# A change to a kernel

A Trainium2 kernel in raw Bass. Each change is traced through the code before it is run; then its result is given, and at the end why.

## The inputs

From the reference program:

~~~python
D_MODEL = 1024
BATCH = 1
SEQ = 512
DEPTH = 1
CHUNK = 64
LOOKBACK_CHUNKS = 8
Q_BLOCK = 128
HEAD_DIM = 64
N_HEADS_A = 8
N_HEADS_B = 8
WIDTH_A = N_HEADS_A * HEAD_DIM
WIDTH_B = N_HEADS_B * HEAD_DIM
REL_CLIP = 128
N_IN = 3 * WIDTH_A + 3 * WIDTH_B + N_HEADS_B + 2 * D_MODEL
_SPLITS = list(np.cumsum([WIDTH_A, WIDTH_A, WIDTH_A, WIDTH_B, WIDTH_B, WIDTH_B,
                          N_HEADS_B, D_MODEL])[:].astype(int))
N_EXPERTS = 64
TOP_K = 8
N_GROUPS = 8
TOPK_GROUPS = 4
EXPERT_FF = 256
SHARED_FF = 256
ROUTED_SCALE = 2.5
EXPERT_BLOCK = 256
EPS = 1e-6
NEG_INF = -1e30
kernel_name = "hybrid_chunked_fox_moe_adaln_trunk"
_drawn_inputs = setup_inputs
def setup_inputs(seed: int = 0) -> dict:
    key = jax.random.key(seed)
    ks = jax.random.split(key, 24)
    f32 = jnp.float32
    def nrm(k, shape, scale):
        return jax.random.normal(k, shape, f32) * scale
    L, D = DEPTH, D_MODEL
    return {
        "x": nrm(ks[0], (BATCH, SEQ, D), 1.0),
        "c": nrm(ks[1], (BATCH, D), 1.0),
        "ada_w": nrm(ks[2], (L, D, 6 * D), 0.5 * D ** -0.5),
        "ada_b": nrm(ks[3], (L, 6 * D), 0.02),
        "mix_norm_g": 1.0 + nrm(ks[4], (L, D), 0.05),
        "w_in": nrm(ks[5], (L, D, N_IN), D ** -0.5),
        "b_fgate": jax.random.uniform(ks[6], (L, N_HEADS_B), f32, 1.0, 4.0),
        "qn_a": 1.0 + nrm(ks[7], (L, HEAD_DIM), 0.05),
        "kn_a": 1.0 + nrm(ks[8], (L, HEAD_DIM), 0.05),
        "qn_b": 1.0 + nrm(ks[9], (L, HEAD_DIM), 0.05),
        "kn_b": 1.0 + nrm(ks[10], (L, HEAD_DIM), 0.05),
        "rel_bias": nrm(ks[11], (L, N_HEADS_A, 2 * REL_CLIP + 1), 0.5),
        "w_proj_a": nrm(ks[12], (L, WIDTH_A, D), WIDTH_A ** -0.5),
        "w_proj_b": nrm(ks[13], (L, WIDTH_B, D), WIDTH_B ** -0.5),
        "w_out": nrm(ks[14], (L, D, D), D ** -0.5),
        "ffn_norm_g": 1.0 + nrm(ks[15], (L, D), 0.05),
        "w_router": nrm(ks[16], (L, D, N_EXPERTS), D ** -0.5),
        "router_bias": nrm(ks[17], (L, N_EXPERTS), 0.01),
        "w_gate_e": nrm(ks[18], (L, N_EXPERTS, D, EXPERT_FF), D ** -0.5),
        "w_up_e": nrm(ks[19], (L, N_EXPERTS, D, EXPERT_FF), D ** -0.5),
        "w_down_e": nrm(ks[20], (L, N_EXPERTS, EXPERT_FF, D), EXPERT_FF ** -0.5),
        "w_gate_s": nrm(ks[21], (L, D, SHARED_FF), D ** -0.5),
        "w_up_s": nrm(ks[22], (L, D, SHARED_FF), D ** -0.5),
        "w_down_s": nrm(ks[23], (L, SHARED_FF, D), SHARED_FF ** -0.5),
    }
def setup_inputs(seed=0):
    import zlib
    import numpy as np
    out = dict(_drawn_inputs(seed))
    spreads = {}
    factors = {'mix_norm_g': 3.594,
     'qn_a': 7.682,
     'kn_a': 8.0,
     'qn_b': 7.954,
     'kn_b': 6.779,
     'rel_bias': 2.778}
    for name, (base, spread) in spreads.items():
        noise = np.random.default_rng([zlib.crc32(name.encode()), seed]).standard_normal(out[name].shape)
        drawn = base * np.exp(spread * noise) if base else spread * noise
        out[name] = __import__('jax').numpy.asarray(drawn.astype(out[name].dtype))
    for name, factor in factors.items():
        out[name] = (out[name] * factor).astype(out[name].dtype)
    return out
~~~

## The kernel

This version passes the check below. Parts that the changes do not touch are left out, as marked.

~~~python
import contextlib
import numpy as np
import concourse.bass as bass
from concourse import mybir
P = 128
D = 1024
S = 512
DH = 64
HA = 8
NH = 16
NT = S // P
KD = D // P
E = 64
NG = 8
TOPG = 4
TOPK = 8
# ... lines 17 to 26 left out
NBLK = 64 + 36
NEXT = NBLK - E
# ... lines 29 to 42 stand in the diff
    f = np.arange(P)[None, :]
    c[:, C_ID:C_ID + P] = p == f
    c[:, C_TEX:C_TEX + P] = p < f
    c[:, C_TIN:C_TIN + P] = p <= f
# ... lines 47 to 56 stand in the diff
    c[:, C_SC:C_SC + 3] = [EPS, DH * EPS, 1.0]
    c[:, C_NEG1:C_NEG1 + P] = -1.0
    causal = np.zeros((P, S), np.float32)
    causal[:, S - P:] = np.where(f > p, NEG, 0.0)
    etab = np.zeros((1, NBLK), np.int32)
    etab[0, :E] = np.arange(E)
    return c, causal, etab
def build(nc, a):
# ... lines 65 to 67 left out
    with st:
        def sb(name, shape, dt=f32):
            return st.enter_context(nc.sbuf_tensor(name, shape, dt))
# ... lines 71 to 77 stand in the diff
        MOD = sb("MOD", [P, 4, D])
        R_HT = sb("R_HT", [P, 4096])
        R_Z = sb("R_Z", [P, 12288])
        R_G = sb("R_G", [P, 8192])
        R_W = sb("R_W", [P, 8192])
        R_T = sb("R_T", [P, 4608])
        R_S = sb("R_S", [P, 3616])
        R_A = sb("R_A", [P, 1024])
        HT = R_HT[:, :].rearrange("p (k s) -> p k s", k=KD)
        Z = R_Z[:, :].rearrange("p (r t n) -> p r t n", r=3, t=NT)
        G = R_G[:, :].rearrange("p (r t n) -> p r t n", r=2, t=NT)
        WR = R_W[:, :].rearrange("p (b k n) -> p b k n", b=2, k=KD)
        AD = R_T[:, 0:4096].rearrange("p (b k n) -> p b k n", b=2, k=KD)
# ... lines 91 to 110 left out
        WSGU = R_W[:, 0:4096].rearrange("p (k n) -> p k n", k=KD)
        WSD = R_W[:, 4096:6144].rearrange("p (k n) -> p k n", k=2)
# ... lines 113 to 128 stand in the diff
        XG = R_G[:, 0:2048].rearrange("p (b n) -> p b n", b=2)
        XT = R_G[:, 2048:4096].rearrange("p (b k s) -> p b k s", b=2, k=KD)
        SIL = R_G[:, 4096:4608].rearrange("p (b n) -> p b n", b=2)
        AR = R_G[:, 4608:5120].rearrange("p (b n) -> p b n", b=2)
# ... lines 133 to 140 stand in the diff
        ssx = sb("ssx", [P, 12])
        QKG = sb("QKG", [P, 2, 2, DH])
# ... lines 143 to 155 left out
        ob = sb("ob", [E, 8])
        OH = sb("OH", [E, 3, NEXT])
        etab = sb("etab_sb", [1, NBLK], i32)
        nover = sb("nover", [1, 1], i32)
        slx = sb("slx", [P, 8, 3])
        slc = sb("slc", [P, NCOL])
        wres = R_A[:, 768:1024].rearrange("p (t e) -> p t e", t=NT)
        wxr = sb("wxr", [P, NT, NEXT])
        gidx = [sb(f"gidx{b}", [P, 1], i32) for b in range(2)]
        ridx = [sb(f"ridx{b}", [P, 1], i32) for b in range(2)]
        PS = st.enter_context(nc.psum_tensor("PS", [P, 8, 512], f32))
        ident = cst[:, C_ID:C_ID + P]
        ones = cst[:, C_ONE:C_ONE + P]
        s_cst, s_rows, s_gn, s_qkg, s_small, s_tab = map(sem, (
            "cst_loaded", "rows_loaded", "gain_loaded", "qk_gains_loaded", "small_loaded", "table_loaded"))
        s_x = [sem(f"x_loaded{t}") for t in range(NT)]
        s_af = [sem(f"first_ada_loaded{u}") for u in range(8)]
        s_rx = sem("x_reciprocals_ready")
        s_rowst, s_ada1, s_mcol, s_hm = map(sem, ("rows_turned", "first_ada_done", "mod_columns_ready", "h_ready"))
        s_modb, s_wf, s_ext, s_extw, s_t4, s_t4c = map(sem, (
            "mod_bias_loaded", "wf_loaded", "ext_built", "ext_written", "bias_tiles_loaded", "causal_loaded"))
        s_ada = [sem(f"ada_loaded{b}") for b in range(2)]
        s_w = [sem(f"w_in_loaded{b}") for b in range(2)]
        s_cact, s_acc, s_ones, s_madd, s_mod2 = map(sem, (
            "c_act_ready", "ada_sums_ready", "ada_spread", "mod_added", "mod2_ready"))
        s_ssx, s_hrow, s_xpose, s_ht = map(sem, ("x_root_ready", "h_row_ready", "h_transposed", "ht_ready"))
        s_f, s_e, s_lf, s_cum, s_cumr = map(sem, ("f_done", "softplus_part", "log_f_ready", "cum_done", "cum_ready"))
        s_proj, s_zfree, s_ss, s_root, s_norm = map(sem, (
            "proj_done", "proj_evacuated", "qk_squares_ready", "qk_roots_ready", "qk_normed"))
        s_t4m, s_stage, s_tb, s_tq, s_qkev, s_s, s_sred, s_nmx, s_exp = map(sem, (
            "bias_masked", "qk_staged", "bias_staged", "qk_transposed", "qkt_ready", "scores_done",
            "scores_taken", "negmax_ready", "probs_ready"))
        s_pt, s_ptd, s_pta, s_pv, s_y = map(sem, (
            "probs_transposed", "pt_ready_dve", "pt_ready_act", "pv_done", "y_ready"))
        s_yt, s_yted, s_ytea, s_wp, s_u, s_m, s_mt, s_mte, s_wo, s_o, s_x2 = map(sem, (
            "y_transposed", "yt_ready_dve", "yt_ready_act", "w_proj_loaded", "u_done", "m_ready",
            "m_transposed", "mt_ready", "w_out_loaded", "out_done", "x2_ready"))
        s_ss2, s_h2, s_h2t, s_h2te, s_ws, s_rt, s_sct, s_sc = map(sem, (
            "x2_root_ready", "h2_row_ready", "h2_transposed", "h2t_ready", "shared_loaded",
            "router_done", "router_scores_ready", "router_scores_turned"))
        s_hb = [sem(f"h2_written{b}") for b in range(2)]
        s_sgu, s_ssil, s_sact, s_sat, s_sate, s_sdn, s_sx = map(sem, (
            "shared_gu_done", "shared_silu_ready", "shared_act_ready", "shared_at_done",
            "shared_at_ready", "shared_down_done", "shared_added"))
        s_sel, s_pos, s_q1, s_ob, s_oend, s_oh1, s_tr, s_trd, s_xm, s_tabs = map(sem, (
            "selected", "positions_done", "slots_ready", "over_counts_ready", "over_ends_done",
            "over_onehot_ready", "tables_transposed", "tables_ready_t", "ext_tables_done", "tables_ready"))
        s_etab = sem("expert_table_loaded")
        s_rxc = sem("token_columns_ready")
        s_w12 = sem("weight_parts_added")
        s_xgi = sem("gather_buffers_set")
        s_wgu = [sem(f"gate_up_loaded{b}") for b in range(2)]
# ... lines 208 to 219 stand in the diff
        def need(eng, s, value):
            if isinstance(value, int) and value <= 0:
                return
            eng.wait_ge(s, value)
# ... lines 224 to 263 left out
        def bc(ap, shape):
            return ap.to_broadcast(shape)
        @block.sync
        def _(sp):
            for row, src in ((0, a["c"]), (8, a["mix_norm_g"]), (16, a["ada_b"][0:2 * D])):
                src = src.rearrange("o (k p) -> (o k) p", p=P) if row == 0 else src.rearrange("(k p) -> k p", p=P)
# ... lines 270 to 294 left out
            sp.dma_start(GN, a["ffn_norm_g"].rearrange("(o d) -> o d", o=1).to_broadcast([P, D])).then_inc(s_gn, 16)
# ... lines 296 to 316 left out
            sp.dma_start(WSGU[:, :, F:2 * F], a["w_up_s"].rearrange("(k p) n -> p k n", p=P)).then_inc(s_ws, 16)
            sp.dma_start(WSD, a["w_down_s"].rearrange("(k p) n -> p k n", p=P)).then_inc(s_ws, 16)
            for t in range(NT):
                sp.wait_ge(s_h2, t + 1)
                sp.dma_start(h2_dram[P * t:P * (t + 1), :], HROW[:, t % 2]).then_inc(s_hb[t % 2], 16)
            def load_expert(j, b, e):
                need(sp, s_gu, j - 1)
                sp.dma_start(WGU[b][:, :, 0:F], a["w_gate_e"][bass.ds(e, 1)].rearrange(
                    "o (k p) n -> p (o k) n", p=P)).then_inc(s_wgu[b], 16)
                sp.dma_start(WGU[b][:, :, F:2 * F], a["w_up_e"][bass.ds(e, 1)].rearrange(
                    "o (k p) n -> p (o k) n", p=P)).then_inc(s_wgu[b], 16)
                need(sp, s_dn, 2 * (j - 1))
                sp.dma_start(WDN[b], a["w_down_e"][bass.ds(e, 1)].rearrange(
                    "o (k p) n -> p (o k) n", p=P)).then_inc(s_wd[b], 16)
# ... lines 331 to 336 stand in the diff
            sp.wait_ge(s_tabs, 1)
            nblk = sp.value_load(nover[0:1, 0:1], min_val=0, max_val=31) + E
            def load_overflow(i, b):
# ... lines 340 to 357 stand in the diff
            pool.memset(extr[:, :], 0.0).then_inc(s_pch, 1)
            pool.wait_ge(s_tab, 16)
            pool.wait_ge(s_pch, 2)
            pool.tensor_copy(extr[:, 383:383 + 2 * REL], tabr[:, NTAB - 1:0:-1]).then_inc(s_ext, 1)
            pool.tensor_copy(extr[:, 0:383], bc(tabr[:, NTAB - 1:NTAB], [HA, 383])).then_inc(s_ext, 1)
            pool.wait_ge(s_ext, 2)
            pool.wait_ge(s_hm, 8)
            pool.dma_start(ext_dram, bc(extr[:, :].unsqueeze(1), [HA, P, EXT])).then_inc(s_extw, 16)
            pool.wait_ge(s_t4, 16)
            pool.memset(T4[0:DH, 0:HA, S - DH:S], NEG).then_inc(s_t4m, 1)
# ... lines 368 to 375 left out
            def stage(i, b, mixer):
# ... lines 377 to 379 left out
                pool.tensor_copy(QS[:, b, 0, :, 0:DH], Z[:, 0, :, bass.ds(h * DH, DH)]).then_inc(s_stage, 1)
                pool.tensor_copy(QS[:, b, 1, :, 0:DH], Z[:, 1, :, bass.ds(h * DH, DH)]).then_inc(s_stage, 1)
                pool.tensor_copy(QS[:, b, 0, :, DH:DH + 1], CUM[:, 0, :, bass.ds(h, 1)]).then_inc(s_stage, 1)
                pool.tensor_copy(QS[:, b, 1, :, DH + 1:DA], CUM[:, 1, :, bass.ds(h, 1)]).then_inc(s_stage, 1)
# ... lines 384 to 391 left out
                    stage(i, b, 0)
            with pool.Fori(HA // 2, NH // 2) as i:
# ... lines 394 to 401 stand in the diff
            pool.memset(XG[:, 1, :], 0.0).then_inc(s_xgi, 1)
            pool.wait_ge(s_xgi, 2)
            pool.wait_ge(s_hb[0], 32)
            pool.wait_ge(s_hb[1], 32)
            def gather(j, b):
                pool.wait_ge(s_sl, SLN * (j + 1))
                need(pool, s_xt, j - 1)
                settle(pool)
                pool.indirect_dma_start(
# ... lines 411 to 441 stand in the diff
            act.wait_ge(s_rowst, 1)
            act.activation(cact[:, :], PS[:, 5, 0:KD], ACT.Silu).then_inc(s_cact, 1)
            act.activation(gcol[:, :, :], PS[:, 5, KD:4 * KD].rearrange("p (r k) -> p r k", r=3), ACT.Copy)\
# ... lines 445 to 458 left out
            act.dma_start(etab[:, :], a["etab"]).then_inc(s_etab, 16)
            act.wait_ge(s_rx, 1)
            def x_row(t):
                if t >= 2:
                    act.wait_ge(s_xpose, 2 * t - 2)
                act.activation(HROW[:, t % 2], X[:, t, :], ACT.Copy, scale=ssx[:, 8 + t:9 + t]).then_inc(s_hrow, 1)
# ... lines 465 to 507 left out
            def exps(h, b):
                act.wait_ge(s_nmx, h + 1)
                need(act, s_y, h - 1)
                for i in range(NT):
                    at = P * (i * (i + 1) // 2)
# ... lines 513 to 538 left out
            for t in range(NT):
                act.wait_ge(s_yt, 2 * t + 2)
                act.activation(YT[:, 4:8, P * t:P * t + P],
                               PS[:, 5 + 2 * (t % 2), :].rearrange("p (k s) -> p k s", k=4), ACT.Copy).then_inc(s_ytea, 1)
            for n in range(8):
                t = n // 2
                act.wait_ge(s_mt, n + 1)
                act.activation(MT[:, 4 * (n % 2):4 * (n % 2) + 4, P * t:P * t + P],
                               PS[:, 4 + n % 4, :].rearrange("p (k s) -> p k s", k=4), ACT.Copy).then_inc(s_mte, 1)
            def take_h2t(t):
                for n in range(2 * t, 2 * t + 2):
                    act.wait_ge(s_h2t, n + 1)
                    act.activation(H2T[:, 4 * (n % 2):4 * (n % 2) + 4, P * t:P * t + P],
                                   PS[:, 4 + n % 4, :].rearrange("p (k s) -> p k s", k=4), ACT.Copy).then_inc(s_h2te, 1)
            for t in range(NT):
                act.wait_ge(s_x2, 2 * t + 2)
                link(act.activation(G[:, 0, t, :], X[:, t, :], ACT.Square, accum_out=ssx[:, t:t + 1]))
                act.activation(ssx[:, 4 + t:5 + t], ssx[:, t:t + 1], ACT.Sqrt, scale=1.0 / D,
                               bias=cst[:, C_SC:C_SC + 1]).then_inc(s_ss2, 1)
# ... lines 558 to 563 left out
                act.wait_ge(s_hb[b], 32)
            for t in range(NT):
                act.wait_ge(s_sgu, t + 1)
                act.activation(SILS[:, t, :], PS[:, t, 0:F], ACT.Silu).then_inc(s_ssil, 1)
            for t in range(NT):
                act.wait_ge(s_sat, t + 1)
                need(act, s_sdn, 2 * (t - 1))
                act.activation(AT[:, t % 2], PS[:, 6, 0:F].rearrange("p (k s) -> p k s", k=2), ACT.Copy)\
                    .then_inc(s_sate, 1)
            def take_xt(j, b):
                act.wait_ge(s_xt, j + 1)
                need(act, s_gu, j - 1)
                act.activation(XT[:, b, 4:8, :], PS[:, 5, :].rearrange("p (k s) -> p k s", k=4), ACT.Copy)\
                    .then_inc(s_xta, 1)
            def silu(j, b):
                act.wait_ge(s_gu, j + 1)
                need(act, s_act, j - 1)
                act.activation(SIL[:, b, :], PS[:, b, 0:F], ACT.Silu).then_inc(s_silu, 1)
            def take_at(j, b):
                act.wait_ge(s_at, j + 1)
# ... lines 584 to 594 stand in the diff
            act.wait_ge(s_tabs, 1)
            nblk = act.value_load(nover[0:1, 0:1], min_val=0, max_val=31) + E
            def step(i, b, more):
                j = 2 * i + b
                take_at(j, b)
# ... lines 600 to 606 stand in the diff
            pair(0)
            with act.Fori(1, PAIRS - 1) as i:
# ... lines 609 to 615 left out
        def _(dve):
            link = Chain(dve, s_dch)
            def ada_sum(u):
                src = AF[u] if u < 8 else AD[:, u % 2]
# ... lines 620 to 702 left out
            def take_scores(h, b):
                dve.wait_ge(s_tb, h + 1)
                need(dve, s_pt, 4 * (h - 1))
                for g, tiles in enumerate(((0, 2), (1,), (3,))):
                    dve.wait_ge(s_s, 3 * h + g + 1)
                    settle(dve)
                    for n, i in enumerate(tiles):
                        w, at = P * (i + 1), P * (i * (i + 1) // 2)
                        src = P if i == 2 else 0
                        ins = dve.tensor_tensor_reduce(
                            out=PB[:, b, at:at + w], in0=PS[:, g, src:src + w], in1=TB[:, b, S - w:S],
                            scale=1.0, scalar=-3e38, op0=ALU.add, op1=ALU.max, accum_out=mx[:, b, 0, i:i + 1])
# ... lines 715 to 717 left out
            def take_pt(h, i):
                dve.wait_ge(s_pt, 4 * h + i + 1)
                at = P * (i * (i + 1) // 2)
# ... lines 721 to 752 left out
            for n in range(8):
                t, cols = n // 2, slice(512 * (n % 2), 512 * (n % 2) + 512)
# ... lines 755 to 767 left out
            for n in range(8):
                t, cols = n // 2, slice(512 * (n % 2), 512 * (n % 2) + 512)
# ... lines 770 to 801 left out
            dve.tensor_scalar(SEL, RP, -2e38, None, ALU.is_lt).then_inc(s_sel, 1)
            dve.wait_ge(s_sel, 1)
            link(dve.tensor_tensor(WT, SC, SEL, ALU.mult))
            link(dve.tensor_reduce(ws[:, 0, :], WT, AX.X, ALU.add))
# ... lines 806 to 827 stand in the diff
                link(dve.tensor_copy(RX[:, lo:hi, :, W_2], left))
                link(dve.tensor_tensor(left, left, RX[:, lo:hi, :, W_2], ALU.subtract))
                link(dve.tensor_copy(RX[:, lo:hi, :, W_3], left))
            split(0, E, WT.rearrange(perm), wres.rearrange(perm))
            def shared_act(t):
                dve.wait_ge(s_ssil, t + 1)
# ... lines 834 to 856 stand in the diff
            dve.wait_ge(s_etab, 16)
            link(dve.tensor_copy(nover[:, :], PS[0:1, 4, 468:469]))
            dve.tensor_copy(etab[:, E:NBLK], PS[0:1, 4, 432:468]).then_inc(s_tabs, 1)
            def shared_add(t):
                for n in range(2 * t, 2 * t + 2):
                    cols = slice(512 * (n % 2), 512 * (n % 2) + 512)
                    dve.wait_ge(s_sdn, n + 1)
                    link(dve.tensor_tensor(G[:, 1, 3, cols], PS[:, 2 + n % 2, :], MOD[:, 3, cols], ALU.mult))
                    link(dve.tensor_tensor(X[:, t, cols], X[:, t, cols], G[:, 1, 3, cols], ALU.add))
                    dve.sem_inc(s_sx, 1)
            def onehot(j, b):
                need(dve, s_ohd, j - 1)
                dve.tensor_tensor(AH[:, b], bc(cst[:, C_SLOT:C_SLOT + P].unsqueeze(1), [P, NT, P]),
                                  bc(PM[:, bass.ds(j, 1), :].rearrange("p o t -> p (o t)").unsqueeze(2), [P, NT, P]),
                                  ALU.is_equal).then_inc(s_ah, 1)
            def slots(j, b):
                def col(c):
                    return slx[:, bass.ds(j % 8, 1), c:c + 1].rearrange("p o c -> p (o c)")
                dve.wait_ge(s_ohd, j + 1)
# ... lines 876 to 882 stand in the diff
                dve.tensor_tensor(col(2), col(0), slc[:, W_3:W_3 + 1], ALU.add).then_inc(s_sl, 1)
                dve.scalar_tensor_tensor(gidx[b][:, :], slc[:, T_HI:T_HI + 1], NOTOK, slc[:, T_LO:T_LO + 1],
                                         ALU.add, ALU.add).then_inc(s_sl, 1)
            def take_xt(j, b):
                dve.wait_ge(s_xt, j + 1)
                need(dve, s_gu, j - 1)
                dve.tensor_copy(XT[:, b, 0:4, :], PS[:, 4, :].rearrange("p (k s) -> p k s", k=4)).then_inc(s_xtd, 1)
            def mul(j, b):
                dve.wait_ge(s_silu, j + 1)
                need(dve, s_at, j - 1)
                dve.tensor_tensor(AR[:, b, :], SIL[:, b, :], PS[:, b, F:2 * F], ALU.mult).then_inc(s_act, 1)
            def take_o(i, j, b):
                need(dve, s_scat[b], 16 * i)
# ... lines 896 to 905 stand in the diff
            nblk = dve.value_load(nover[0:1, 0:1], min_val=0, max_val=31) + E
            onehot(0, 0)
            onehot(1, 1)
            shared_add(0)
            slots(0, 0)
            onehot(2, 0)
            slots(1, 1)
            onehot(3, 1)
            shared_add(1)
            shared_add(2)
            take_xt(0, 0)
            shared_add(3)
            take_xt(1, 1)
            slots(2, 0)
            slots(3, 1)
            mul(0, 0)
            def step(i, b, more):
                j = 2 * i + b
                onehot(j + 4, b)
                with more(dve, j + 1):
                    mul(j + 1, 1 - b)
                take_xt(j + 2, b)
# ... lines 928 to 935 left out
            def if_block(eng, j):
                return eng.If(j < nblk)
# ... lines 938 to 950 stand in the diff
            def spread(us):
                for u in us:
                    ins = mm(PS[:, 4 + (u % 4) // 2, HC * (u % 2):HC * (u % 2) + HC], ones, ACC[:, u % 4],
# ... lines 954 to 967 left out
            def ada_by_feature(u):
# ... lines 969 to 973 left out
                for half in range(2):
                    out, cols = PS[:, 4, 2 * u + half:2 * u + half + 1], slice(P * half, P * half + P)
# ... lines 976 to 1028 left out
            def scores(h, b):
                pe.wait_ge(s_qkev, 2 * h + 2)
                for g, tiles in enumerate(((0, 2), (1,), (3,))):
                    need(pe, s_sred, 3 * h - 2 + g)
                    for i in tiles:
                        at = P if i == 2 else 0
# ... lines 1035 to 1037 left out
            def turn_p(h, b, i):
                at = P * (i * (i + 1) // 2)
# ... lines 1040 to 1047 left out
            def pv(h, i):
                at = P * (i * (i + 1) // 2)
# ... lines 1050 to 1140 left out
            def shared_gate_up(t):
                need(pe, s_x2, 5 + t)
                for k in range(KD):
                    ins = mm(PS[:, t, :], H2T[:, k, P * t:P * t + P], WSGU[:, k, :], start=k == 0, stop=k == KD - 1)
                ins.then_inc(s_sgu, 1)
# ... lines 1146 to 1161 left out
            for t in range(NT):
                for j in range(t + 1):
                    mm(PS[:, 4, E * t:E * t + E], cst[:, C_TEX:C_TEX + P] if j == t else ones, SEL[:, j, :],
                       start=j == 0, stop=j == t)
# ... lines 1166 to 1179 stand in the diff
                for k in range(2):
                    ins = pe.transpose(PS[:, 6, P * k:P * k + P], ACTS[:, t, P * k:P * k + P], ident)
                ins.then_inc(s_sat, 1)
            def shared_down(t):
                pe.wait_ge(s_sate, t + 1)
                for half in range(2):
                    need(pe, s_sx, 2 * t + half - 1)
                    for k in range(2):
# ... lines 1188 to 1204 stand in the diff
                pe.wait_ge(s_ah, j + 1)
                need(pe, s_sl, SLN * j)
                for t in range(NT):
                    ins = mm(PS[:, 7, 0:NCOL], AH[:, b, t, :], RX[:, bass.ds(j, 1), t, :].rearrange("p o c -> p (o c)"),
                             start=t == 0, stop=t == NT - 1)
                ins.then_inc(s_ohd, 1)
            def turn_x(i, j, b):
                pe.wait_ge(s_gat[b], 16 * (i + 1))
                need(pe, s_xtd, j)
                need(pe, s_xta, j)
                for half in range(2):
                    for k in range(4):
                        ins = pe.transpose(PS[:, 4 + half, P * k:P * k + P],
                                           XG[:, b, 512 * half + P * k:512 * half + P * k + P], ident)
                ins.then_inc(s_xt, 1)
            def gate_up(i, j, b):
                pe.wait_ge(s_xtd, j + 1)
                pe.wait_ge(s_xta, j + 1)
                pe.wait_ge(s_wgu[b], 32 * (i + 1))
                need(pe, s_act, j - 1)
                for k in range(KD):
                    ins = mm(PS[:, b, :], XT[:, b, k, :], WGU[b][:, k, :], start=k == 0, stop=k == KD - 1)
                ins.then_inc(s_gu, 1)
            def turn_act(j, b):
                pe.wait_ge(s_act, j + 1)
# ... lines 1230 to 1232 left out
                ins.then_inc(s_at, 1)
            def down(i, j, b):
# ... lines 1235 to 1241 stand in the diff
                    ins.then_inc(s_dn, 1)
            pe.wait_ge(s_sact, 4)
            shared_turn(1)
            shared_down(0)
            pe.wait_ge(s_tabs, 1)
            slot_rows(0, 0)
            slot_rows(1, 1)
            shared_turn(2)
            shared_down(1)
            shared_turn(3)
            shared_down(2)
            turn_x(0, 0, 0)
            shared_down(3)
            turn_x(0, 1, 1)
            slot_rows(2, 0)
            slot_rows(3, 1)
            gate_up(0, 0, 0)
            pe.wait_ge(s_sx, 8)
            nblk = pe.value_load(nover[0:1, 0:1], min_val=0, max_val=31) + E
            def step(i, b, more):
                j = 2 * i + b
                with more(pe, j + 1):
                    gate_up(i + b, j + 1, 1 - b)
                turn_act(j, b)
                turn_x(i + 1, j + 2, b)
                slot_rows(j + 4, b)
                down(i, j, b)
            def pair(i):
                for b in range(2):
                    step(i, b, always)
            pair(0)
# ... lines 1273 to 1299 left out
~~~

## The check

Each version is built for the chip and then run in the instruction-level simulator with its race detector on. The run must end, and the outputs must be finite and agree with the reference within bounds. A version can fail by a data race, a semaphore race, a deadlock, NaN or inf, wrong values, a read of memory that it has not written, or a refusal by the build. The simulator fills memory that was never written with NaN and refuses most reads of bytes that still belong to an earlier tile. The race detector takes semaphore waits and drains, with what follows from them, as order. Queue order serves between TensorE's matmuls and transposes, except in the row-tile case below; on another engine it does not order a compute instruction's write after an earlier compute instruction's read, whatever the distance. It also counts as data races, when nothing orders them, two engines on one PSUM bank and 32-partition quadrant, reads included; two matmuls from different row tiles of one tiling mode into one bank and quadrant; and two Pool instructions in which different Q7 cores both read or both write the same 16 partitions, the cores being counted from each operand's start partition. A wait on an engine's compute instruction covers its earlier compute instructions. Most reads of SBUF or PSUM bytes last written under another tensor's name are refused, padding included.

## Change 1, to the kernel above

~~~diff
--- before.py
+++ after.py
@@ -29,14 +29,12 @@
 PAIRS = E // 2
 OVER_GROUPS, OVER_PAIRS = 4, 4
 NEG = -1e30
-NOROW = 8192.0
 NOTOK = 1024.0
-T_HI, T_LO, R_HI, R_LO, W_1, W_2, W_3, NCOL = range(8)
+T_HI, T_LO, W_1, W_2, W_3, NCOL = range(6)
 SLN = 4
 C_ID, C_TEX, C_TIN, C_ONE, C_SLOT = 0, 128, 256, 384, 512
-C_TOKG, C_TOKR, C_M, C_E, C_LOW, C_SC, C_NEG1 = 640, 644, 648, 684, 685, 749, 757
-C_TOK3 = 757 + 128
-C_N = C_TOK3 + 12
+C_TOK2, C_M, C_E, C_LOW, C_SC, C_NEG1 = 640, 648, 684, 685, 749, 757
+C_N = 757 + 128
 def constants():
     c = np.zeros((P, C_N), np.float32)
     p = np.arange(P)[:, None]
@@ -47,10 +45,8 @@
     c[:, C_ONE:C_ONE + P] = 1.0
     c[:, C_SLOT:C_SLOT + P] = f + 1
     token = p + P * np.arange(NT)[None]
-    c[:, C_TOKR:C_TOKR + NT] = token % 8 * TOPK
-    c[:, C_TOK3 + T_HI:C_TOK3 + 12:3] = token // 8 * 8 - NOTOK
-    c[:, C_TOK3 + T_LO:C_TOK3 + 12:3] = token % 8
-    c[:, C_TOK3 + R_HI:C_TOK3 + 12:3] = token // 8 * 8 * TOPK - NOROW
+    c[:, C_TOK2 + T_HI:C_TOK2 + 8:2] = token // 8 * 8 - NOTOK
+    c[:, C_TOK2 + T_LO:C_TOK2 + 8:2] = token % 8
     c[:, C_M:C_M + NEXT] = np.arange(NEXT)[None]
     c[:, C_E:C_E + 1] = p
     c[:, C_LOW:C_LOW + 64] = (np.arange(8)[None, :] < np.arange(8)[:, None]).reshape(1, 64)
@@ -71,7 +67,6 @@
         def sem(name):
             return st.enter_context(nc.semaphore(name))
         h2_dram = nc.dram_tensor("h2_rows", (S, D), f32).ap()
-        routed_dram = nc.dram_tensor("routed_rows", (S * TOPK, D), f32).ap()
         ext_dram = nc.dram_tensor("bias_rows", (HA, P, EXT), f32).ap()
         cst = sb("cst", [P, C_N])
         X = sb("X", [P, NT, D])
@@ -113,16 +108,16 @@
         WRT = R_W[:, 6144:6656].rearrange("p (k n) -> p k n", k=KD)
         SILS = R_S[:, 1024:2048].rearrange("p (t n) -> p t n", t=NT)
         ACTS = R_S[:, 2048:3072].rearrange("p (t n) -> p t n", t=NT)
-        RX = R_HT[:, 0:1400].bitcast(bf16).rearrange("p (j t c) -> p j t c", j=NBLK, t=NT)
+        RX = R_HT[:, 0:1000].bitcast(bf16).rearrange("p (j t c) -> p j t c", j=NBLK, t=NT)
         PM = R_HT[:, 1400:1800].rearrange("p (j t) -> p j t", j=NBLK)
         def tab(at):
             return R_HT[:, at:at + 256].rearrange("p (t e) -> p t e", t=NT)
-        SC, BI, MB, RP, SEL, WT, Q1, RV = (tab(1800 + 256 * n) for n in range(8))
+        SC, BI, MB, RP, SEL, WT, Q1 = (tab(1800 + 256 * n) for n in range(7))
         M8 = R_A[:, 512:768].rearrange("p (g v) -> p g v", g=32)
         GT = R_HT[:, 3336:3592].rearrange("p (t g u) -> p t g u", t=NT, g=NG)
         GE = R_HT[:, 3592:3848].rearrange("p (t g u) -> p t g u", t=NT, g=NG)
         SCT = R_A[0:E, 0:512]
-        Q1T, WTT, RVT = R_A[0:E, 0:512], R_A[0:E, 512:1024], R_S[0:E, 3072:3584]
+        Q1T, WTT = R_A[0:E, 0:512], R_A[0:E, 512:1024]
         WX = R_Z[:, :].rearrange("p (b n) -> p b n", b=2)
         WGU = [WX[:, b, 0:4096].rearrange("p (k n) -> p k n", k=KD) for b in range(2)]
         WDN = [WX[:, b, 4096:6144].rearrange("p (k n) -> p k n", k=2) for b in range(2)]
@@ -133,8 +128,6 @@
         AT = R_G[:, 5120:5632].rearrange("p (b k s) -> p b k s", b=2, k=2)
         OB = R_G[:, 5632:7680].rearrange("p (b n) -> p b n", b=2)
         AH = R_S[:, 0:512].bitcast(bf16).rearrange("p (b t s) -> p b t s", b=2, t=NT)
-        FB = [R_W[:, 0:4096], R_W[:, 4096:8192], R_Z[:, 0:4096], R_Z[:, 4096:8192], R_Z[:, 8192:12288],
-              R_G[:, 0:4096], R_G[:, 4096:8192], R_W[:, 0:4096]]
         cact = sb("cact", [P, KD])
         gcol = sb("gcol", [P, 3, KD])
         mcol = sb("mcol", [P, 2, KD])
@@ -208,12 +201,11 @@
         s_wd = [sem(f"down_loaded{b}") for b in range(2)]
         s_gat = [sem(f"gathered{b}") for b in range(2)]
         s_scat = [sem(f"scattered{b}") for b in range(2)]
-        s_ah, s_ohd, s_sl, s_xt, s_xtd, s_xta, s_gu, s_silu, s_act, s_at, s_ate, s_dn, s_oed, s_oea, s_ri = map(sem, (
+        s_ah, s_ohd, s_sl, s_xt, s_xtd, s_xta, s_gu, s_silu, s_act, s_at, s_ate, s_dn, s_oe, s_ri = map(sem, (
             "onehot_ready", "slots_done", "slot_rows_ready", "x_transposed", "xt_ready_dve",
             "xt_ready_act", "gu_done", "silu_ready", "act_ready", "act_transposed", "at_ready",
-            "down_done", "o_ready_dve", "o_ready_act", "row_index_ready"))
-        s_routed, s_fin, s_out = map(sem, ("all_scattered", "out_ready", "out_written"))
-        s_fb = [sem(f"final_loaded{n}") for n in range(8)]
+            "down_done", "o_ready", "row_index_ready"))
+        s_out = sem("residual_written")
         s_idle = sem("idle")
         s_dch, s_ach, s_pch = map(sem, ("dve_chain", "act_chain", "pool_chain"))
         block = st.enter_context(nc.Block())
@@ -331,6 +323,9 @@
             sp.wait_ge(s_o, 8)
             load_expert(0, 0, 0)
             load_expert(1, 1, 1)
+            for t in range(NT):
+                sp.wait_ge(s_sx, 2 * t + 2)
+                sp.dma_start(a["out"][P * t:P * (t + 1), :], X[:, t, :]).then_inc(s_out, 16)
             with sp.Fori(1, PAIRS) as i:
                 for b in range(2):
                     load_expert(2 * i + b, b, 2 * i + b)
@@ -340,18 +335,6 @@
                 e = sp.value_load(etab[0:1, bass.ds(2 * i + b, 1)], min_val=0, max_val=E - 1)
                 load_expert(2 * i + b, b, e)
             overflow_blocks(sp, nblk, load_overflow)
-            sp.wait_ge(s_routed, 1)
-            for n in range(2 * NT):
-                t, cols = n // 2, slice(512 * (n % 2), 512 * (n % 2) + 512)
-                if n == 7:
-                    sp.wait_ge(s_fin, 1)
-                sp.dma_start(FB[n].rearrange("p (k d) -> p k d", k=TOPK), routed_dram[
-                    P * TOPK * t:P * TOPK * (t + 1), cols].rearrange("(p k) d -> p k d", k=TOPK)).then_inc(s_fb[n], 16)
-            for n in range(2 * NT):
-                t, cols = n // 2, slice(512 * (n % 2), 512 * (n % 2) + 512)
-                sp.wait_ge(s_fin, n + 1)
-                sp.dma_start(a["out"][P * t:P * (t + 1), cols], X[:, t, cols]).then_inc(s_out, 16)
-            sp.wait_ge(s_out, 16 * 2 * NT)
         @block.gpsimd
         def _(pool):
             pool.memset(CUM[:, :, :, 0:HA], 0.0).then_inc(s_pch, 1)
@@ -394,8 +377,8 @@
                 for b in range(2):
                     stage(i, b, 1)
             pool.wait_ge(s_o, 8)
-            pool.tensor_copy(RX[:, :, :, 0:3], bc(cst[:, C_TOK3:C_TOK3 + 12].rearrange(
-                "p (t c) -> p t c", t=NT).unsqueeze(1), [P, NBLK, NT, 3])).then_inc(s_rxc, 1)
+            pool.tensor_copy(RX[:, :, :, 0:2], bc(cst[:, C_TOK2:C_TOK2 + 8].rearrange(
+                "p (t c) -> p t c", t=NT).unsqueeze(1), [P, NBLK, NT, 2])).then_inc(s_rxc, 1)
             pool.wait_ge(s_mt, 8)
             pool.wait_ge(s_ss2, 4)
             pool.memset(XG[:, 0, :], 0.0).then_inc(s_xgi, 1)
@@ -411,31 +394,35 @@
                     out=XG[:, b, :], out_offset=None, in_=h2_dram,
                     in_offset=bass.IndirectOffsetOnAxis(ap=gidx[b][:, 0:1], axis=0),
                     bounds_check=S - 1, oob_is_err=False).then_inc(s_gat[b], 16)
-            def scatter(j, b):
-                pool.wait_ge(s_oed, j + 1)
-                pool.wait_ge(s_oea, j + 1)
+            def scatter(i, b):
+                j = 2 * i + b
+                pool.wait_ge(s_oe, 2 * j + 2)
                 pool.wait_ge(s_ri, j + 1)
+                need(pool, s_scat[1 - b], 16 * (i + b))
                 settle(pool)
                 pool.indirect_dma_start(
-                    out=routed_dram, out_offset=bass.IndirectOffsetOnAxis(ap=ridx[b][:, 0:1], axis=0),
-                    in_=OB[:, b, :], in_offset=None,
-                    bounds_check=S * TOPK - 1, oob_is_err=False).then_inc(s_scat[b], 16)
+                    out=a["out"], out_offset=bass.IndirectOffsetOnAxis(ap=ridx[b][:, 0:1], axis=0),
+                    in_=OB[:, b, :], in_offset=None, compute_op=ALU.add,
+                    bounds_check=S - 1, oob_is_err=False).then_inc(s_scat[b], 16)
             for j in range(4):
                 gather(j, j % 2)
             nblk = pool.value_load(nover[0:1, 0:1], min_val=0, max_val=31) + E
-            with pool.Fori(0, PAIRS) as i:
+            pool.wait_ge(s_out, 16 * NT)
+            def move_pair(i):
                 for b in range(2):
-                    scatter(2 * i + b, b)
+                    scatter(i, b)
                     gather(2 * i + b + 4, b)
+            move_pair(0)
+            with pool.Fori(1, PAIRS) as i:
+                move_pair(i)
             def move_overflow(i, b):
-                scatter(2 * i + b, b)
+                scatter(i, b)
                 gather(2 * i + b + 4, b)
             overflow_blocks(pool, nblk, move_overflow)
             for b in range(2):
                 pool.wait_ge(s_scat[b], 16 * ((nblk + (1 - b)) // 2))
             for b in range(2):
                 pool.wait_ge(s_gat[b], 16 * ((nblk + (1 - b)) // 2) + 32)
-            pool.sem_inc(s_routed, 1)
         @block.scalar
         def _(act):
             link = Chain(act, s_ach)
@@ -584,11 +571,6 @@
                 need(act, s_dn, 2 * (j - 1))
                 act.activation(AT[:, b], PS[:, 6, 0:F].rearrange("p (k s) -> p k s", k=2), ACT.Copy)\
                     .then_inc(s_ate, 1)
-            def take_o(i, j, b):
-                act.wait_ge(s_dn, 2 * j + 2)
-                need(act, s_scat[b], 16 * i)
-                act.activation(OB[:, b, 512:1024], PS[:, 3, :], ACT.Copy,
-                               scale=slx[:, bass.ds(j % 8, 1), 2:3].rearrange("p o c -> p (o c)")).then_inc(s_oea, 1)
             take_xt(0, 0)
             take_xt(1, 1)
             silu(0, 0)
@@ -600,7 +582,6 @@
                 with more(act, j + 1):
                     silu(j + 1, 1 - b)
                 take_xt(j + 2, b)
-                take_o(i, j, b)
             def pair(i):
                 for b in range(2):
                     step(i, b, always)
@@ -806,22 +787,29 @@
             link(dve.reciprocal(ws[:, 1, :], ws[:, 0, :]))
             link(dve.tensor_tensor(WT, WT, bc(ws[:, 1, :].unsqueeze(2), [P, NT, E]), ALU.mult))
             link(dve.tensor_scalar(WT, WT, ROUTED_SCALE, None, ALU.mult))
-            for t in range(NT):
-                link(dve.tensor_tensor_scan(RV[:, t, :], cst[:, C_ONE:C_ONE + E], SEL[:, t, :], 0.0, ALU.mult, ALU.add))
-            link(dve.tensor_tensor(RV, RV, SEL, ALU.subtract))
-            link(dve.tensor_tensor(RV, RV, bc(cst[:, C_TOKR:C_TOKR + NT].unsqueeze(2), [P, NT, E]), ALU.add))
             dve.wait_ge(s_pos, 1)
-            link(dve.scalar_tensor_tensor(Q1, PS[:, 4, 0:256].rearrange("p (t e) -> p t e", t=NT), 1.0, SEL,
-                                          ALU.add, ALU.mult))
-            dve.sem_inc(s_q1, 1)
             link(dve.tensor_scalar(ob[:, 0:1], PS[0:E, 4, 256:257], float(P) + 0.5, None, ALU.is_gt))
             link(dve.tensor_scalar(ob[:, 1:2], PS[0:E, 4, 256:257], 2.0 * P + 0.5, None, ALU.is_gt))
             link(dve.tensor_scalar(ob[:, 2:3], PS[0:E, 4, 256:257], 3.0 * P + 0.5, None, ALU.is_gt))
             link(dve.tensor_tensor(ob[:, 3:4], ob[:, 0:1], ob[:, 1:2], ALU.add))
             dve.tensor_tensor(ob[:, 3:4], ob[:, 3:4], ob[:, 2:3], ALU.add).then_inc(s_ob, 1)
+            link(dve.scalar_tensor_tensor(Q1, PS[:, 4, 0:256].rearrange("p (t e) -> p t e", t=NT), 1.0, SEL,
+                                          ALU.add, ALU.mult))
+            dve.sem_inc(s_q1, 1)
+            dve.wait_ge(s_oend, 1)
+            m36 = cst[0:E, C_M:C_M + NEXT]
+            link(dve.tensor_copy(ob[:, 4:5], PS[0:E, 4, 0:1]))
+            link(dve.tensor_tensor(ob[:, 5:6], ob[:, 4:5], ob[:, 3:4], ALU.subtract))
+            link(dve.tensor_scalar(OH[:, 0, :], m36, ob[:, 5:6], None, ALU.is_ge))
+            link(dve.scalar_tensor_tensor(OH[:, 0, :], m36, ob[:, 4:5], OH[:, 0, :], ALU.is_lt, ALU.mult))
+            link(dve.tensor_scalar(OH[:, 1, :], m36, ob[:, 5:6], 1.0, ALU.subtract, ALU.add))
+            dve.scalar_tensor_tensor(OH[:, 1, :], OH[:, 1, :], float(P), OH[:, 0, :], ALU.mult, ALU.mult)\
+                .then_inc(s_oh1, 1)
+            for n, (dst, bank) in enumerate(((Q1T, 5), (WTT, 6))):
+                dve.wait_ge(s_tr, n + 1)
+                dve.tensor_copy(dst, PS[0:E, bank, :]).then_inc(s_trd, 1)
             perm = "p t e -> p e t"
             link(dve.tensor_copy(PM[:, 0:E, :], Q1.rearrange(perm)))
-            link(dve.tensor_copy(RX[:, 0:E, :, R_LO], RV.rearrange(perm)))
             def split(lo, hi, w, left):
                 link(dve.tensor_copy(RX[:, lo:hi, :, W_1], w))
                 link(dve.tensor_tensor(left, w, RX[:, lo:hi, :, W_1], ALU.subtract))
@@ -834,23 +822,10 @@
                 dve.tensor_tensor(ACTS[:, t, :], SILS[:, t, :], PS[:, t, F:2 * F], ALU.mult).then_inc(s_sact, 1)
             shared_act(0)
             shared_act(1)
-            dve.wait_ge(s_oend, 1)
-            m36 = cst[0:E, C_M:C_M + NEXT]
-            link(dve.tensor_copy(ob[:, 4:5], PS[0:E, 4, 0:1]))
-            link(dve.tensor_tensor(ob[:, 5:6], ob[:, 4:5], ob[:, 3:4], ALU.subtract))
-            link(dve.tensor_scalar(OH[:, 0, :], m36, ob[:, 5:6], None, ALU.is_ge))
-            link(dve.scalar_tensor_tensor(OH[:, 0, :], m36, ob[:, 4:5], OH[:, 0, :], ALU.is_lt, ALU.mult))
-            link(dve.tensor_scalar(OH[:, 1, :], m36, ob[:, 5:6], 1.0, ALU.subtract, ALU.add))
-            dve.scalar_tensor_tensor(OH[:, 1, :], OH[:, 1, :], float(P), OH[:, 0, :], ALU.mult, ALU.mult)\
-                .then_inc(s_oh1, 1)
-            for n, (dst, bank) in enumerate(((Q1T, 5), (WTT, 6), (RVT, 7))):
-                dve.wait_ge(s_tr, n + 1)
-                dve.tensor_copy(dst, PS[0:E, bank, :]).then_inc(s_trd, 1)
             shared_act(2)
             shared_act(3)
             dve.wait_ge(s_xm, 1)
-            for col, dst in enumerate((PM[:, E:NBLK, :], wxr[:, :, :].rearrange("p t m -> p m t"),
-                                       RX[:, E:NBLK, :, R_LO])):
+            for col, dst in enumerate((PM[:, E:NBLK, :], wxr[:, :, :].rearrange("p t m -> p m t"))):
                 link(dve.tensor_copy(dst, PS[:, 4, 144 * col:144 * (col + 1)].rearrange("p (t m) -> p m t", t=NT)))
             split(E, NBLK, wxr[:, :, :].rearrange("p t m -> p m t"), wxr[:, :, :].rearrange("p t m -> p m t"))
             dve.wait_ge(s_rxc, 1)
@@ -876,7 +851,7 @@
                 need(dve, s_xt, j - 1)
                 dve.tensor_copy(slc[:, :], PS[:, 7, 0:NCOL]).then_inc(s_sl, 1)
                 dve.wait_ge(s_sl, SLN * j + 1)
-                dve.scalar_tensor_tensor(col(1), slc[:, R_HI:R_HI + 1], NOROW, slc[:, R_LO:R_LO + 1],
+                dve.scalar_tensor_tensor(col(1), slc[:, T_HI:T_HI + 1], NOTOK, slc[:, T_LO:T_LO + 1],
                                          ALU.add, ALU.add).then_inc(s_sl, 1)
                 dve.tensor_tensor(col(0), slc[:, W_1:W_1 + 1], slc[:, W_2:W_2 + 1], ALU.add).then_inc(s_w12, 1)
                 dve.wait_ge(s_w12, j + 1)
@@ -896,10 +871,12 @@
                 dve.wait_ge(s_sl, SLN * (j + 1))
                 dve.tensor_copy(ridx[b][:, :], slx[:, bass.ds(j % 8, 1), 1:2].rearrange("p o c -> p (o c)"))\
                     .then_inc(s_ri, 1)
-                dve.wait_ge(s_dn, 2 * j + 1)
-                dve.tensor_scalar(OB[:, b, 0:512], PS[:, 2, :],
-                                  slx[:, bass.ds(j % 8, 1), 2:3].rearrange("p o c -> p (o c)"), None,
-                                  ALU.mult).then_inc(s_oed, 1)
+                for half in range(2):
+                    dve.wait_ge(s_dn, 2 * j + 1 + half)
+                    dve.scalar_tensor_tensor(OB[:, b, 512 * half:512 * half + 512], PS[:, 2 + half, :],
+                                             slx[:, bass.ds(j % 8, 1), 2:3].rearrange("p o c -> p (o c)"),
+                                             MOD[:, 3, 512 * half:512 * half + 512], ALU.mult, ALU.mult)\
+                        .then_inc(s_oe, 1)
             dve.wait_ge(s_tabs, 1)
             for b in range(2):
                 dve.wait_ge(s_hb[b], 32)
@@ -938,13 +915,6 @@
             step(PAIRS - 1, 0, always)
             step(PAIRS - 1, 1, if_block)
             overflow_blocks(dve, nblk, lambda i, b: step(i, b, if_block))
-            for n in range(2 * NT):
-                t, cols = n // 2, slice(512 * (n % 2), 512 * (n % 2) + 512)
-                dve.wait_ge(s_fb[n], 16)
-                for w in (2048, 1024, 512):
-                    link(dve.tensor_tensor(FB[n][:, 0:w], FB[n][:, 0:w], FB[n][:, w:2 * w], ALU.add))
-                link(dve.tensor_tensor(FB[n][:, 0:512], FB[n][:, 0:512], MOD[:, 3, cols], ALU.mult))
-                dve.tensor_tensor(X[:, t, cols], X[:, t, cols], FB[n][:, 0:512], ALU.add).then_inc(s_fin, 1)
         @block.tensor
         def _(pe):
             mm = pe.matmul
@@ -1166,14 +1136,14 @@
             for j in range(NT):
                 ins = mm(PS[0:E, 4, 256:257], SEL[:, j, :], ones[:, 0:1], start=j == 0, stop=j == NT - 1)
             ins.then_inc(s_pos, 1)
-            shared_gate_up(3)
             pe.wait_ge(s_ob, 1)
             mm(PS[0:E, 4, 0:1], cst[0:E, C_TIN:C_TIN + E], ob[:, 3:4], start=True, stop=True).then_inc(s_oend, 1)
             pe.wait_ge(s_q1, 1)
-            for bank, src in ((5, Q1), (6, WT), (7, RV)):
+            for bank, src in ((5, Q1), (6, WT)):
                 for t in range(NT):
                     ins = pe.transpose(PS[0:E, bank, P * t:P * t + P], src[:, t, :], ident)
                 ins.then_inc(s_tr, 1)
+            shared_gate_up(3)
             def shared_turn(t):
                 pe.wait_ge(s_sact, t + 1)
                 need(pe, s_sate, t)
@@ -1188,17 +1158,14 @@
                         ins = mm(PS[:, 2 + half, :], AT[:, t % 2, k, :], WSD[:, k, 512 * half:512 * half + 512],
                                  start=k == 0, stop=k == 1)
                     ins.then_inc(s_sdn, 1)
-            pe.wait_ge(s_trd, 3)
+            pe.wait_ge(s_trd, 2)
             shared_turn(0)
             pe.wait_ge(s_oh1, 1)
             for t in range(NT):
                 at = NEXT * t
                 mm(PS[:, 4, at:at + NEXT], Q1T[:, P * t:P * t + P], OH[:, 0, :], start=True, stop=False)
                 mm(PS[:, 4, at:at + NEXT], cst[0:E, C_NEG1:C_NEG1 + P], OH[:, 1, :], start=False, stop=True)
-            for n, src in ((1, WTT), (2, RVT)):
-                for t in range(NT):
-                    at = 144 * n + NEXT * t
-                    mm(PS[:, 4, at:at + NEXT], src[:, P * t:P * t + P], OH[:, 0, :], start=True, stop=True)
+                mm(PS[:, 4, 144 + at:144 + at + NEXT], WTT[:, P * t:P * t + P], OH[:, 0, :], start=True, stop=True)
             mm(PS[0:1, 4, 432:468], cst[0:E, C_E:C_E + 1], OH[:, 0, :], start=True, stop=True)
             mm(PS[0:1, 4, 468:469], ob[:, 3:4], ones[0:E, 0:1], start=True, stop=True).then_inc(s_xm, 1)
             def slot_rows(j, b):
@@ -1235,7 +1202,7 @@
                 pe.wait_ge(s_ate, j + 1)
                 pe.wait_ge(s_wd[b], 16 * (i + 1))
                 for half in range(2):
-                    need(pe, s_oea if half else s_oed, j)
+                    need(pe, s_oe, 2 * j - 1 + half)
                     for k in range(2):
                         ins = mm(PS[:, 2 + half, :], AT[:, b, k, :], WDN[b][:, k, 512 * half:512 * half + 512],
                                  start=k == 0, stop=k == 1)
~~~

### Trace

1. Hunks in order.
 - Constants: `NOROW`, `R_HI`, `R_LO` go; columns are now `T_HI, T_LO, W_1, W_2, W_3`, `NCOL` = 5; `C_TOK2` sits at 640..647 and `C_N` = 885.
 - `routed_dram`, `RV`, `RVT`, `FB` go; `RX` shrinks to `R_HT[:, 0:1000]`.
 - Semaphores: `s_oed`/`s_oea` become `s_oe`; `s_routed`, `s_fin`, `s_fb` go; `s_out` now counts residual writes.
 - sync: `X` is written to `a["out"]` after `s_sx`; the final sum loads go.
 - gpsimd: two `RX` columns are filled; the scatter accumulates into `a["out"]`, chained on `s_scat[1 - b]`.
 - scalar: `take_o` goes.
 - vector: rank scan removed; the `ob` counts move before `Q1`; the overflow one-hot and the `Q1T`/`WTT` copies move before `split(0, E, ...)`; `take_o` does both halves; the final sum goes.
 - tensor: `shared_gate_up(3)` moves after the table transposes; bank 7 transposes go; the `s_trd` wait is 2; `down` waits on `s_oe`.

2. Sizes. `RX`: 1000 fp32 words give 2000 bf16 elements, and 100 * 4 * 5 = 2000. `C_TOK2 + T_HI : +8 : 2` takes 640, 642, 644, 646, which is NT = 4 entries; `T_LO` takes the odd ones, and `C_M` starts at 648. `C_TOK2:C_TOK2 + 8` viewed with t = 4 gives c = 2, matching `RX[:, :, :, 0:2]`. Values -1024..-520 in steps of 8 are exact in bf16. Closed.

3. Row index. `col(1)` = `T_HI` + 1024 + `T_LO`. Token 511 gives (504 - 1024) + 1024 + 7 = 511. An empty slot sums to zero and gives 1024, which `bounds_check=S - 1` drops. Within one block a token occurs once, because a block serves one expert. The Trainium skill says that a repeated row in one accumulating DMA loses additions; this index does not repeat a valid row.

4. Can two accumulating scatters touch one row in flight? The skill's DMA page asks for a wait on the earlier DMA's semaphore. Block 0: the value is 0 and is skipped. Block 1 (i=0, b=1): `s_scat[0]` >= 16. Block 2: `s_scat[1]` >= 16. Block 63 (i=31, b=1): `s_scat[0]` >= 512, the 32 scatters on buffer 0. Each scatter waits for the one before it. The residual is ordered by `pool.wait_ge(s_out, 16 * NT)` = 64, the full total of four DMAs. Closed.

5. Does the new sync wait on `s_sx` stall the loads? Experts 0 and 1 are loaded first. `shared_add` depends on `shared_down`, not on expert 2. Gathers 0..3 precede the `s_out` wait on the pool queue, and `turn_x(0, 0, 0)` and `turn_x(0, 1, 1)` need only gathers 0 and 1. No cycle appears.

6. `take_o` counts. `s_oe` rises by 2 per block. `down` for j waits 2j - 1 for bank 2 and 2j for bank 3: for j=1, 1 and 2; for j=63, 125 and 126. These are exactly the reads of block j - 1. The scatter waits for 2j + 2, both halves. The operation has one PSUM tensor (`PS[:, 2 + half, :]`), one SBUF tensor (`MOD`) and a pointer scalar, which is legal. `OB[:, b]` is guarded by `s_scat[b]` >= 16i. Closed.

7. The reordered table on bank 4. PE leaves positions in `PS[:, 4, 0:256]` and counts in `PS[0:E, 4, 256:257]`, then raises `s_pos`. The vector engine now does the `ob` steps, ending with
 `dve.tensor_tensor(ob[:, 3:4], ob[:, 3:4], ob[:, 2:3], ALU.add).then_inc(s_ob, 1)`,
 and only then
 `link(dve.scalar_tensor_tensor(Q1, PS[:, 4, 0:256]...` followed by `dve.sem_inc(s_q1, 1)`.
 PE runs `pe.wait_ge(s_ob, 1)` and then
 `mm(PS[0:E, 4, 0:1], cst[0:E, C_TIN:C_TIN + E], ob[:, 3:4], start=True, stop=True).then_inc(s_oend, 1)`.
 `pe.wait_ge(s_q1, 1)` stands after that matmul.

8. Is there any order between that matmul and the `Q1` read? `s_ob` reaches 1 when the `ob` sum completes, which is before `Q1`. The matmul waits on nothing issued later on the vector queue. `Q1` waits for nothing from the matmul either; `dve.wait_ge(s_oend, 1)` follows it. In the old order `Q1` preceded the `ob` steps, so `s_ob` covered it. Now a TensorE write to bank 4, partitions 0..63, column 0 is unordered with a VectorE read of bank 4, all partitions, columns 0..255. They share the bytes of column 0, and bank and quadrants 0 and 1. The Trainium skill's PSUM page says that such a pair raises a collision and that hardware does not arbitrate. The expert 0 position could also become a cumulative overflow count. This is followed to failure: a data race.

9. The moved table copies. `WTT` is `R_A[0:E, 512:1024]`, and `wres` is `R_A[:, 768:1024]`. The vector engine now writes `WTT` with `dve.tensor_copy(dst, PS[0:E, bank, :]).then_inc(s_trd, 1)` and afterwards calls `split(0, E, WT.rearrange(perm), wres.rearrange(perm))`, whose second operation writes `left`, that is `wres`. Partitions 0..63 of columns 768..1023 are `WTT` for t = 2 and 3. PE reads `WTT[:, P * t:P * t + P]` after `s_trd` >= 2 and `s_oh1`, both met before `split`.

10. Does another wait hold PE until `split` is over? Between them PE has `shared_gate_up(3)` and `shared_turn(0)`, which waits for `s_sact` 1, raised by `shared_act(0)` after `split`. PE therefore reads `WTT` after `split` on the queue. An order through `s_sact` then exists, so the suspected race in step 9 becomes a certain overwrite: the weights of tokens 256..511 in overflow blocks are replaced by split residues. If any expert has more than 128 tokens, its overflow outputs for tokens 256..511 are wrong. That is a second fault, of values rather than order.

11. Remaining waits. `s_trd` gets two increments and is awaited at 2; `s_tr` is raised twice. Banks 5 and 6 are copied before `shared_turn(0)` reuses bank 6. The vector engine waits on `s_tr` before `shared_act(0)`, while PE transposes before `shared_gate_up(3)`; no circular wait follows. The `WTT` group opens with `start=True` after the `Q1T` pair has closed, in other columns, so no partial sum is cut.

12. Weighing. The bank 4 pair of step 8 is unordered on every schedule and comes early, before any expert block. The `WTT` overwrite of step 10 comes later and needs overflow experts to show. The race is expected to be reported first, by the detector, on the matmul into `PS[0:E, 4, 0:1]` against the `Q1` read.

Verdict before the run: it fails with a data race (chance of passing: 3 in 100).

### Result

The version failed with a data race.

~~~text
PsumBankConflict: PSUM bank conflict (core 0): PE WRITE(PS) and the earlier DVE READ(PS) both use PSUM bank 4, partitions 0-31, and nothing orders them: the earlier instruction is DVE instruction #576 and engine PE is only synchronized with DVE instructions through #575.
Prior Instruction I-2333 : DVE TensorScalarPtr out=[dt.float32@R_HT_set+3336:[[4096, 128], [1, 256]]] in=[dt.float32@PS_set+2048:[[4096, 128], [1, 256]], 1, dt.float32@R_HT_set+2824:[[4096, 128], [1, 256]]] op0=AluOpType.add reverse0=False op1=AluOpType.mult reverse1=False apply_transpose=False is_tensor_scalar_addr=False is_scalar_tensor_tensor=True is_tensor_tensor_scan=False negate_second_output=False  update:S[dve_chain]++1
Current Instruction I-4301 :  PE Matmult wait:S[over_counts_ready]>=1 out=[dt.float32@PS_set+2048:[[4096, 64], [1, 1]]] in=[dt.float32@ob_set+3:[[8, 64], [1, 1]], dt.float32@cst_set+256:[[885, 64], [1, 64]]] start_tensor_calc=True stop_tensor_calc=True tile_size=(64, 64) tile_position=(0, 0)  update:S[over_ends_done]++1
~~~

## Trying a fix

Step 8 found it: I-4301, released by `over_counts_ready`, covers the vector engine only through #575; #576, I-2333, is the `Q1` read of bank 4. The matmul must wait on `s_q1`, keeping the new order. Step 10's `wres` overwrite of `WTT` needs separate bytes.

~~~diff
--- before.py
+++ after.py
@@ -153,5 +153,5 @@
         slx = sb("slx", [P, 8, 3])
         slc = sb("slc", [P, NCOL])
-        wres = R_A[:, 768:1024].rearrange("p (t e) -> p t e", t=NT)
+        wres = tab(3592)
         wxr = sb("wxr", [P, NT, NEXT])
         gidx = [sb(f"gidx{b}", [P, 1], i32) for b in range(2)]
@@ -1138,6 +1138,6 @@
             ins.then_inc(s_pos, 1)
             pe.wait_ge(s_ob, 1)
+            pe.wait_ge(s_q1, 1)
             mm(PS[0:E, 4, 0:1], cst[0:E, C_TIN:C_TIN + E], ob[:, 3:4], start=True, stop=True).then_inc(s_oend, 1)
-            pe.wait_ge(s_q1, 1)
             for bank, src in ((5, Q1), (6, WT)):
                 for t in range(NT):
~~~

The `Q1` read ends before `s_q1` rises, so the matmul follows it; `Q1` does not wait for `s_oend`, so no cycle forms. `tab(3592)` covers columns 3592 to 3847, where `RV` stood and where only `GE` remains, likely dead by then; `Q1` ends at 3592. `WTT` then survives `split`. The remaining risk is a later fault in the accumulating scatter that the first stop hid. Chance of passing: 85 in 100.

The patched version passed the check.

The run reports no unordered pair on bank 4 and its outputs agree; the patched version was not run on a chip. It cures the fault: the matmul now follows the `Q1` read. It gives up the overlap of the two, and the vector engine's new order stays. The `wres` move was not tested alone. The forecast's "only `GE` remains" is false: `HT` views all of `R_HT`, so it spans those columns too. The lines that use `GE` and `HT` are left out; that both are dead by then is inferred from the version before the change, which passed and wrote `RV` to the same columns earlier on the vector queue.

## Why change 1 failed

Deciding rule, from the Trainium skill's PSUM page and the simulator's check: accesses of two engines to one bank and quadrant must be ordered, reads included. Before the change `Q1` preceded the counts, so a wait on `s_ob` covered the read.

A run on a chip can go wrong when the two overlap: the PSUM page describes a collision error with mostly wrong read data. The write can also replace column 0 positions on partitions 0 to 63 before they are read.

The trace in hindsight. Step 8 decided it: it set the matmul on `s_ob` against the later `Q1` read. The result settles the order question of steps 7 and 8. It does not reach the second fault of steps 9 and 10, the `split` residues over `WTT`; that overwrite follows from the printed order, but was not run alone. The patched version does not have it: `wres` moves to `tab(3592)`, the columns that `RV` held before the change.

To carry over. When instructions before a semaphore increment are reordered, list every access that the old increment covered and check that each of the waiter's accesses that conflicts with one is still ordered with it; on a PSUM bank and quadrant, any two accesses of different engines conflict. For buffers that share columns, check also that no write of the other buffer falls between a value's write and its last read, as happened with `wres` and `WTT`.
